# A change to a kernel

A Trainium2 kernel in raw Bass. Each change is traced through the code before it is run; then its result is given, and at the end why.

## The inputs

From the reference program:

~~~python
D_MODEL = 1024
BATCH = 1
SEQ = 256
DEPTH = 2
DEC_BATCH = 8
DEC_SEQ = 4
PAST_LEN = 1024
PAGE_SIZE = 128
HEAD_DIM = 64
ROT_DIM = HEAD_DIM // 4
ROPE_THETA = 500000.0
EPS = 1e-6
BLK = 128
NEG = -1e30
H_A = 8
Q_LORA = 384
KV_LORA = 256
NOPE_A = 64
ROPE_A = 32
V_A = 64
MLA_SCALE = (NOPE_A + ROPE_A) ** -0.5
H_B = 8
DIL_PATTERNS = ((128, 1), (512, 4), (2048, 16))
B_WINDOW = 2048
H_C = 16
KV_C = 4
C_WINDOW = 128
F_DENSE = 2816
N_EXPERTS = 8
TOP_K = 2
F_EXPERT = 3584
N_AB = (DEPTH + 1) // 2
N_C = DEPTH // 2
OFF_KV = Q_LORA
OFF_KR = Q_LORA + KV_LORA
OFF_B = Q_LORA + KV_LORA + ROPE_A
D_IN_AB = OFF_B + 3 * H_B * HEAD_DIM
D_CAT_AB = H_A * V_A + H_B * HEAD_DIM
D_QKV_C = (H_C + 2 * KV_C) * HEAD_DIM
kernel_name = 'hybrid_mla_dilated_swa_sink_moe_step'
F32 = jnp.float32
~~~

The reference program's inputs, by name, type and shape:

~~~text
x_prompt: float32 [1, 256, 1024]
x_sample: float32 [8, 4, 1024]
c_prompt: float32 [1, 1024]
c_sample: float32 [8, 1024]
cache_mla_ckv: float32 [1, 80, 128, 256]
cache_mla_krope: float32 [1, 80, 128, 32]
cache_b_k: float32 [1, 8, 1024, 8, 64]
cache_b_v: float32 [1, 8, 1024, 8, 64]
cache_c_k: float32 [1, 8, 128, 4, 64]
cache_c_v: float32 [1, 8, 128, 4, 64]
page_table: int32 [8, 8]
w_ada: float32 [2, 1024, 6144]
b_ada: float32 [2, 6144]
g_pre_mix: float32 [2, 1024]
g_post_mix: float32 [2, 1024]
g_pre_ffn: float32 [2, 1024]
g_post_ffn: float32 [2, 1024]
w_in_ab: float32 [1, 1024, 2208]
g_q_a: float32 [1, 384]
w_q_b: float32 [1, 384, 768]
g_kv_a: float32 [1, 256]
w_kv_b: float32 [1, 256, 8, 128]
w_out_ab: float32 [1, 1024, 1024]
w_ffd_in: float32 [1, 1024, 5632]
w_ffd_out: float32 [1, 2816, 1024]
w_qkv_c: float32 [1, 1024, 1536]
sinks_c: float32 [1, 16]
w_out_c: float32 [1, 1024, 1024]
w_router: float32 [1, 1024, 8]
b_router: float32 [1, 8]
w_moe_in: float32 [1, 8, 1024, 7168]
w_moe_out: float32 [1, 8, 3584, 1024]
~~~

## The kernel

This version passes the check below. Parts that the changes do not touch are left out, as marked.

~~~python
from contextlib import ExitStack
import numpy as np
import concourse.bass as bass
from concourse import mybir
F32 = mybir.dt.float32
I32 = mybir.dt.int32
U32 = mybir.dt.uint32
ALU = mybir.AluOpType
ACT = mybir.ActivationFunctionType
AX_X = mybir.AxisListType.X
D, P, KD = 1024, 128, 8
NTP, NB, TS = 256, 8, 4
NS = NB * TS
NT = NTP + NS
TILES = [(0, 128), (128, 128), (256, 32)]
# ... lines 16 to 19 left out
FD, NE, FE = 2816, 8, 3584
NFD, NFE = FD // P, FE // P
# ... lines 22 to 26 left out
MLA_SCALE = float(NOPE + RA) ** -0.5
HD_SCALE = float(HD) ** -0.5
EPS, NEG = 1e-6, -1e30
THETA = 500000.0
NARROW, EXTRA = 64, 16
# ... lines 32 to 37 stand in the diff
NMSLOT = 7
MIX = 14336
TAIL = NMSLOT * SLOT
BCOLS = 5 * 128
C_ID, C_ONE, C_UP, C_IC, C_I8 = 0, 128, 256, 384, 384 + PICK
C_RA = C_I8 + 8
C_RB = C_RA + 3 * 64
C_CM = C_RB + 3 * 32
C_EPS = C_CM + 128
NCST = C_EPS + 1
M_A, M_B, M_C, M_SB, M_NA, M_NB = 0, 384, 768, 1152, 1152 + BCOLS, 1152 + BCOLS + 256
# ... lines 49 to 90 left out
GROUPS = ("B", "A", "B", "A")
# ... lines 92 to 126 left out
    at, slot, before, arrived, total = {}, {}, {}, {}, [0] * NSLOT
    holds = [None] * NSLOT
    for n, (kind, j, dmas) in enumerate(plan):
        i = n if n < NSLOT else min(range(NSLOT), key=lambda i: done[holds[i]])
        before[n] = None if n < NSLOT else at[holds[i]]
# ... lines 132 to 145 left out
def build(nc, t_in, t_out):
    plan, at, slot, before, arrived = ring_plan()
# ... lines 148 to 155 left out
    with ctx:
        def sb(name, shape, dt=F32):
            return ctx.enter_context(nc.sbuf_tensor(name, shape, dt))
        def sem(name):
            return ctx.enter_context(nc.semaphore(name))
# ... lines 161 to 163 left out
        xT = sb("xT", [P, KD, NT])
        work = sb("work", [P, 3 * KD * NT])
        z = sb("z", [P, 6624])
        o_or_q = sb("o_or_q", [P, KD * NT])
# ... lines 168 to 170 left out
        coef = sb("coef", [P, 4, KD, 9])
        cst = sb("cst", [P, NCST])
# ... lines 173 to 185 left out
        ss = sb("ss", [P, 3, 6])
        hT = work[:, 0:2304].rearrange("p (k n) -> p k n", k=KD)
        fT = work[:, 2304:4608].rearrange("p (k n) -> p k n", k=KD)
        sq = work[:, 4608:6912].rearrange("p (k n) -> p k n", k=KD)
# ... lines 190 to 240 left out
        def wslot(c):
            n = slots[c % NMSLOT]
            return big[:, n * SLOT:n * SLOT + SLOT]
        act_a = z[:, 0:FCH * 256].rearrange("p (j n) -> p j n", j=FCH)
# ... lines 245 to 259 stand in the diff
        E_BANK = ((0, 1, 2, 1), (3, 1, 2, 1))
        G_BANK = (0, 1, 2)
# ... lines 262 to 265 left out
        gate = rt[:, 84:96].rearrange("p (t n) -> p t n", t=3)
        oh = rt[:, 96:144].rearrange("p (w t n) -> p w t n", w=2, t=3)
        mask = rt[:, 144:168].rearrange("p (t n) -> p t n", t=3)
        gates = rt[:, 168:195].rearrange("p (n t) -> p n t", t=3)
        posm = rt[:, 195:222].rearrange("p (n t) -> p n t", t=3)
        cur = rt[:, 222:228].rearrange("p (w t) -> p w t", w=2)
# ... lines 272 to 274 left out
        passes_i = rt[:, 267:268].bitcast(I32)
        silu_d = z[:, 22 * NT:23 * NT]
        ps = ctx.enter_context(nc.psum_tensor("ps", [P, 8 * 512], F32))
        def bank(i, n=512, at_=0, rows=P):
            return ps[0:rows, 512 * i + at_:512 * i + at_ + n]
        ident = cst[:, C_ID:C_ID + 128]
# ... lines 281 to 288 left out
        sq_done, sq_added, stat_done, std_done = sem("squares_done"), sem("squares_added"), sem("sums_done"), sem("std_done")
        h_part, h_done, x_upd = sem("h_before_shift"), sem("h_done"), sem("x_updated")
# ... lines 291 to 308 left out
        y_tp, y_cp, s_out = sem("y_transposed"), sem("y_copied"), sem("stored")
        s_out0 = sem("stored_layer0")
        s_out1 = sem("stored_layer1")
        chain_v = sem("vector_chain")
        htok_tp, htok_cp, lg_done, lg_cp = sem("htok_transposed"), sem("htok_copied"), sem("logits_done"), sem("logits_copied")
        ge_done, msk_done, pos_done, pass_rdy = sem("gate_exp_done"), sem("route_masks_done"), sem("positions_done"), sem("passes_ready")
        e_gu, e_si, e_act = sem("e_gate_up_done"), sem("e_silu_done"), sem("e_act_done")
# ... lines 316 to 328 stand in the diff
        s_tp, s_pcA, s_pcV = sem("group_probs_transposed"), sem("group_probsT_copied_act"), sem("group_probsT_copied_vec")
        s_pv, s_o, s_oc = sem("group_values_used"), sem("group_rows_done"), sem("group_rows_copied")
# ... lines 331 to 376 left out
            return copy(kcT_c[:, i, :, :], bank(b, 256).rearrange("p (j n) -> p j n", j=2))
        def copy_fill(copy, s, i, f, n):
# ... lines 379 to 384 stand in the diff
        for kind, j, _n in plan:
            g = j // 3
            used.append({
# ... lines 388 to 397 left out
        def _(sp):
# ... lines 399 to 415 left out
            def put(kind, j):
# ... lines 417 to 421 left out
                if kind == "in_ab":
                    c0, w = ((0, 384), (384, 288), (672, 512), (1184, 512), (1696, 512))[j]
# ... lines 424 to 478 left out
            def expert_loads(it, e):
# ... lines 480 to 495 left out
                for q in range(FCH):
# ... lines 497 to 499 left out
                    else:
                        sp.wait_ge(e_g, FCH * it + (j + 1))
                    put_out(q)
            def pass_body(it0):
                with sp.Fori(0, NE) as e:
                    expert_loads(it0 + e, e)
# ... lines 506 to 509 left out
            sp.wait_ge(pass_rdy, 1)
            npass = sp.value_load(passes_i[0:1, :], min_val=1, max_val=MAXPASS)
# ... lines 512 to 517 stand in the diff
            gp.dma_start(ptab[:, :], t_in["page_table"].rearrange("b g -> (b g)").rearrange("(a n) -> a n", a=1)).then_inc(s_pt, 16)
            gp.dma_start(gqkv[:, 0:QL], t_in["g_q_a"].broadcast_to([P, QL])).then_inc(s_ld, 16)
            gp.dma_start(gqkv[:, QL:QL + KV], t_in["g_kv_a"].broadcast_to([P, KV])).then_inc(s_ld, 16)
            gp.dma_start(sinks[:, :], t_in["sinks_c"].broadcast_to([P, HC])).then_inc(s_ld, 16)
            gp.dma_start(brout[:, :], t_in["b_router"].broadcast_to([P, NE])).then_inc(s_ld, 16)
            with nc.allow_non_contiguous_dma(reason="64 single values"):
                gp.dma_start(sinkr[:, :], t_in["sinks_c"].rearrange("a (h o) -> h a o", o=1).broadcast_to([HC, TS, 1])).then_inc(s_ld, 16)
            gp.dma_start(wrout[:, :, :], t_in["w_router"][0].rearrange("(k p) e -> p k e", p=P)).then_inc(s_ld, 16)
            gp.dma_start(kvb[:, :, :], t_in["w_kv_b"][0].rearrange("(c p) h n -> p c (h n)", p=P)).then_inc(s_ld, 16)
            gp.dma_start(msk, t_in["msk"][:, :]).then_inc(s_ld, 16)
            def store(dst, src, s):
                gp.dma_start(dst, src).then_inc(s, 16)
# ... lines 530 to 543 left out
            for g in range(2):
                if g:
                    gp.wait_ge(k_used, KT_AT[2])
                with gp.Fori(0, 4) as b:
                    for i in range(NPG):
                        page = gp.value_load(ptab[0:1, bass.ds(NPG * b + (4 * NPG * g + i), 1)], min_val=0, max_val=kr.shape[0] - 1)
                        gp.dma_start(krb[:, bass.ds(32 * b + 128 * i, 32)],
                                     kr[bass.ds(page, 1), :, :].rearrange("a s c -> (a s) c")).then_inc(s_kr, 16)
            gp.wait_ge(z_rdy, 11)
            gp.wait_ge(z_cp, 24)
            store(t_out["p_ck"][:, :], z_c[:, 1, 1024:1280], s_out1)
# ... lines 555 to 573 stand in the diff
            def landed(kind, j):
                pe.wait_ge(s_in[slot_of(kind, j)], arrived[at[(kind, j)]])
            def sums(n):
                if n % 2 or n == 0:
                    pe.wait_ge(sq_added, (n + 1) // 2 + 1)
                    mm(bank(7, NT), ones, sq[:, 0, :], start=True, stop=True).then_inc(stat_done, 1)
                    return
                for k in range(KD):
                    pe.wait_ge(sq_done, 8 * n + k + 1)
                    last = mm(bank(7, NT), ones, sq[:, k, :], start=(k == 0), stop=(k == KD - 1))
                last.then_inc(stat_done, 1)
# ... lines 585 to 1038 left out
            for t, (t0, n) in enumerate(TILES):
                for kk in range(2):
                    i = 2 * t + kk
                    if i >= 2:
                        pe.wait_ge(htok_cp, i - 1)
                    for k in range(4):
                        last = tp(bank(4 + i % 2, 128, 128 * k, n), hT[:, 4 * kk + k, t0:t0 + n], ident)
                    last.then_inc(htok_tp, 1)
            pe.wait_ge(msk_done, 1)
            for t in range(3):
                for tt in range(t + 1):
                    last = mm(bank(1, 8, 8 * t), cst[:, C_UP:C_UP + 128] if tt == t else ones, mask[:, tt, :],
                              start=(tt == 0), stop=(tt == t))
# ... lines 1052 to 1074 stand in the diff
                pe.wait_ge(e_act, NFE * it + (4 * j + 5))
                if j:
                    pe.wait_ge(e_tc, FCH * it + j)
# ... lines 1078 to 1080 left out
            def narrow_in(it, j, g, w):
                b = E_BANK[j % 2][0]
                if j >= 2 and g == 0:
                    pe.wait_ge(e_act, NFE * it + (4 * j - 3))
# ... lines 1085 to 1110 left out
            def ffn_in(it, cols):
                for j in range(FCH):
                    w = [wslot(2 * j + g).rearrange("p (k m) -> p k m", k=KD) for g in range(2)]
                    if cols:
                        weights_in(it, 2 * j)
                        weights_in(it, 2 * j + 1)
                        for i in range(4):
                            wide_in(it, j, i, w, cols)
                    else:
# ... lines 1120 to 1128 stand in the diff
                    w = wslot(q).rearrange("p (f m) -> p f m", f=4)
                    for i in range(4):
                        half, m = i // 2, i % 2
                        for d in range(2):
                            last = mm(ps[64 * d:64 * d + 64, 512 * 5:512 * 6], actT[:, q, 128 * m + 64 * half:128 * m + 64 * half + 64],
                                      w[:, i, 512 * d:512 * d + 512], start=(q == 0 and i == 0), stop=(q == FCH - 1 and i == 3))
# ... lines 1135 to 1215 stand in the diff
                        pe.br("first_done")
            def first_pass():
                pe.br_cond(**to_over(tokens_of(0), 0))
                for e in range(NE):
                    with nc.body(f"small{e}", valid_engines=[pe.engine]):
                        if e + 1 < NE:
                            tokens = tokens_of(e + 1)
                            ahead = pe.mark_branch_hint_location()
# ... lines 1224 to 1230 stand in the diff
                            pe.br("first_done").branch_hint(ahead)
                for e in range(NE):
                    with nc.body(f"over{e}", valid_engines=[pe.engine]):
                        hidden_copied(e, 0)
                        pe.br_cond(tokens_of(e) > P, on_true=f"most{e}", on_false=f"full{e}")
                    large(e, P, f"full{e}", f"over{e + 1}")
                for e in range(NE):
                    large(e, CAP, f"most{e}", f"past{e}")
                    if e + 1 < NE:
                        with nc.body(f"past{e}", valid_engines=[pe.engine]):
# ... lines 1241 to 1264 stand in the diff
                return nc.scalar.activation(out, in_, f, **kw)
            def fn_copy(out, in_):
                return fn(out, in_, ACT.Copy)
            def std(n):
                act.wait_ge(stat_done, n + 1)
                fn(rstd[:, :], bank(7, NT), ACT.Sqrt, scale=1.0 / D, bias=cst[:, C_EPS:C_EPS + 1]).then_inc(std_done, 1)
            def add_shift(n, l, w):
                for k in range(KD):
                    act.wait_ge(h_part, 9 * n + k + 2)
                    fn(hT[:, k, 0:NTP], hT[:, k, 0:NTP], ACT.Identity, bias=mod[:, l, 24 * w + k, 0:1]).then_inc(h_done, 1)
# ... lines 1275 to 1300 left out
            for j, w in enumerate((384, 288, 512, 512, 512)):
# ... lines 1302 to 1334 left out
                if j < 2:
                    act.wait_ge(z_cp, nz)
                    for t, (t0, n) in enumerate(TILES):
                        last = fn(ss[0:n, t, 2 + j:3 + j], ss[0:n, t, j:j + 1], ACT.Sqrt, scale=1.0 / (QL, KV)[j],
                                  bias=cst[0:n, C_EPS:C_EPS + 1])
# ... lines 1340 to 1417 left out
            def unit_out(u):
# ... lines 1419 to 1430 left out
                else:
                    for r in range(2):
                        for j in range(2):
                            c0 = 512 * out_bank(u) + 64 * j + 16 * (2 * j + r)
# ... lines 1435 to 1501 left out
            for j in range(3):
                for t, (t0, n) in enumerate(TILES):
# ... lines 1504 to 1520 left out
                    nz += 1
                    if nz - 15 <= NLATE:
# ... lines 1523 to 1528 stand in the diff
            act.wait_ge(s_out1, 4 * 16)
            for t, (t0, n) in enumerate(TILES):
                for kk in range(2):
                    i = 2 * t + kk
                    act.wait_ge(htok_tp, i + 1)
                    fn(htok[t][0:n, 512 * kk:512 * kk + 512], bank(4 + i % 2, 512, 0, n), ACT.Copy).then_inc(htok_cp, 1)
            act.wait_ge(lg_cp, 1)
            fn(gate[:, :, 1:2], gate[:, :, 0:1], ACT.Exp).then_inc(ge_done, 1)
            def gather_copy(idx):
# ... lines 1538 to 1587 stand in the diff
            nv = [0]
            def link(ins):
                nv[0] += 1
                ins.then_inc(chain_v, 1)
                dve.wait_ge(chain_v, nv[0])
            def sample(t, k0=0, k1=KD):
                return t[:, k0:k1, NTP:NT].rearrange("p k (b t) -> p k b t", t=TS)
            def per_batch(t):
                return t[:, :, 1:9].unsqueeze(3).broadcast_to([P, KD, NB, TS])
# ... lines 1597 to 1612 left out
            def add_square(n, k):
# ... lines 1614 to 1616 left out
                ins = V.tensor_tensor(sq[:, 0, :], sq[:, 0, :], sq[:, k, :], ALU.add)
# ... lines 1618 to 1621 left out
            def post_norm(n, m, w):
                g = coef[:, 2 * w + 1, :, :]
                for k in range(KD):
                    if m == 3:
                        dve.wait_ge(sq_done, 8 * n + k + 1)
                    else:
                        dve.wait_ge(f_cp, 8 * m + k + 1)
                    add_square(n, k)
                    V.tensor_scalar(fT[:, k, 0:NTP], fT[:, k, 0:NTP], g[:, k, 0:1], None, ALU.mult)
                    last = V.tensor_tensor(fT[:, k, NTP:NT].rearrange("p (b t) -> p b t", t=TS),
                                           fT[:, k, NTP:NT].rearrange("p (b t) -> p b t", t=TS),
                                           g[:, k, 1:9].unsqueeze(2).broadcast_to([P, NB, TS]), ALU.mult)
                link(last)
                dve.wait_ge(std_done, n + 1)
                link(V.reciprocal(rinv[:, :], rstd[:, :]))
                base = nv[0]
                def scaled(k):
                    nv[0] += 1
                    V.tensor_tensor(fT[:, k, :], fT[:, k, :], rinv[:, :], ALU.mult).then_inc(chain_v, 1)
                scaled(0)
                for k in range(KD):
                    if k + 1 < KD:
                        scaled(k + 1)
                    dve.wait_ge(chain_v, base + k + 1)
                    V.tensor_tensor(xT[:, k, :], xT[:, k, :], fT[:, k, :], ALU.add).then_inc(x_upd, 1)
# ... lines 1647 to 1918 left out
            for p0, p1 in ((NS, 64), (64, P)):
                V.memset(o_or_q[p0:p1, 0:D], 0.0)
            V.memset(oh, 0.0)
# ... lines 1922 to 1930 stand in the diff
            link(last)
            for t, (t0, n) in enumerate(TILES):
# ... lines 1933 to 1945 left out
            link(last)
            V.tensor_tensor(mask, oh[:, 0, :, :], oh[:, 1, :, :], ALU.add).then_inc(msk_done, 1)
            dve.wait_ge(ge_done, 1)
# ... lines 1949 to 1958 stand in the diff
                                        op0=ALU.add, op1=ALU.mult))
            link(V.tensor_scalar(posm[:, 0:NE, :].rearrange("p n t -> p t n"), pm_t, -1.0, None, ALU.add))
            link(V.tensor_reduce(passes, bank(1, 8, 24), AX_X, ALU.max))
            for q in range(1, MAXPASS):
                V.tensor_scalar(cnt[:, q:q + 1], passes, float(CAP * q), None, ALU.is_gt)
            V.memset(cnt[:, MAXPASS:MAXPASS + 1], 1.0)
            link(V.memset(cnt[:, 0:1], 0.0))
# ... lines 1966 to 2039 stand in the diff
        "w_in_ab", "g_q_a", "w_q_b", "g_kv_a", "w_kv_b", "w_out_ab", "w_ffd_in", "w_ffd_out", "w_qkv_c", "sinks_c",
        "w_out_c", "w_router", "b_router", "w_moe_in", "w_moe_out"]
_OUTS = [("y_prompt", (NTP, D), (1, NTP, D)), ("y_sample", (NS, D), (NB, TS, D)),
# ... lines 2043 to 2048 left out
def kernel(**inputs):
# ... lines 2050 to 2052 left out
    arrays, t_in, t_out = {}, {}, {}
    cst, msk = shape_constants()
    for name, a in [(n, inputs[n]) for n in _INS] + [("cst", cst), ("msk", msk)]:
        a = np.ascontiguousarray(a)
        arrays[f"in_{name}"] = a
        t_in[name] = nc.dram_tensor(f"in_{name}", a.shape, mybir.dt.from_np(a.dtype), kind="ExternalInput").ap()
    for name, shape, _ in _OUTS:
        t_out[name] = nc.dram_tensor(f"out_{name}", shape, F32, kind="ExternalOutput").ap()
# ... lines 2061 to 2063 left out
~~~

## The check

Each version is built for the chip and then run in the instruction-level simulator with its race detector on. The run must end, and the outputs must be finite and agree with the reference within bounds. A version can fail by a data race, a semaphore race, a deadlock, NaN or inf, wrong values, a read of memory that it has not written, or a refusal by the build. The simulator fills memory that was never written with NaN and refuses most reads of bytes that still belong to an earlier tile.

## Change 1, to the kernel above

~~~diff
--- before.py
+++ after.py
@@ -32,6 +32,8 @@
 CAP = P + EXTRA
 MAXPASS = -(-NT // CAP)
 PICK = CAP + P
+ROWS = CAP * MAXPASS
+STORES = 7
 FCH = FE // 512
 SLOT = 4096
 NSLOT = 4
@@ -245,15 +247,26 @@
         act_b = z[:, FCH * 256:FCH * (256 + 3 * CAP)].rearrange("p (j i n) -> p j i n", j=FCH, i=3)
         a_at = FCH * (256 + 3 * CAP)
         actT = z[:, a_at:a_at + FCH * 256].rearrange("p (j n) -> p j n", j=FCH)
-        oeT = z[:, a_at:a_at + KD * CAP].rearrange("p (k n) -> p k n", k=KD)
         tail = big[:, TAIL:NSLOT * SLOT + MIX]
         hsel = tail[:, 0:KD * CAP].rearrange("p (k n) -> p k n", k=KD)
-        putT = [tail[:, KD * CAP:KD * CAP + NT], tail[0:EXTRA, KD * CAP + NT:KD * CAP + 2 * NT]]
+        place_at = KD * CAP
+        dprod = tail[:, place_at:place_at + 48].rearrange("p (w t n) -> p w t n", w=2, t=3)
+        dpos = tail[:, place_at + 48:place_at + 72].rearrange("p (t n) -> p t n", t=3)
+        destf = tail[:, place_at + 72:place_at + 78].rearrange("p (w t) -> p w t", w=2)
+        dest = tail[:, place_at + 80:place_at + 86].bitcast(I32)
+        offf = tail[0:1, place_at + 96:place_at + 136].rearrange("p (w n) -> p w n", w=5)
+        offs = tail[0:1, place_at + 144:place_at + 168].bitcast(I32)
         rt = tail[:, KD * CAP + 2 * NT:2048]
         sil = [gqkv[:, 0:256], gqkv[:, 256:512]]
-        otok = [work[:, 0:512], work[:, 512:1024], work[0:EXTRA, 1024:2048]]
-        rest_rows, rest_put = work[:, 1024:2048], tail[:, KD * CAP + NT:KD * CAP + 2 * NT]
-        gpl = work[:, 2 * D:2 * D + 2]
+        o_half = [work[:, 0:512], work[:, 512:1024]]
+        o_rest = work[:, 1024:1280]
+        zeros = work[:, 2304:3328]
+        xtk = work[:, 2304:3328]
+        post_last = o_or_q[:, D + 3 * PICK:D + 3 * PICK + KD * NS].rearrange("p (k n) -> p k n", k=KD)
+        xtk_rest = work[0:EXTRA, 3328:4352]
+        r_at = [[wslot(0)[:, 2048 * t + 1024 * w:2048 * t + 1024 * w + D] for w in range(2)] for t in range(2)]
+        r_at.append([wslot(1)[:, 1024 * w:1024 * w + D] for w in range(2)])
+        x_last, squares = wslot(1)[0:NS, 2048:3072], wslot(1)[:, 3072:4096]
         cnt_i = work[0:1, 2 * D + 8:2 * D + 16].bitcast(I32)
         htok = [work[:, 4608:4608 + D], work[:, 4608 + D:4608 + 2 * D], o_or_q[:, 0:D]]
         pick = o_or_q[:, D:D + 3 * PICK].rearrange("p (t n) -> p t n", t=3)
@@ -316,13 +329,14 @@
         e_in = [sem(f"expert_weights_in{i}") for i in range(NMSLOT)]
         e_g, e_o = sem("e_gate_weights_used"), sem("e_out_weights_used")
         e_t, e_tc = sem("e_act_turned"), sem("e_act_turned_copied")
-        e_oeA, e_oeV, e_tp = sem("e_outT_copied_act"), sem("e_outT_copied_vec"), sem("e_out_tokens_ready")
+        e_tok, e_st = sem("e_tokens_loaded"), sem("e_rows_stored")
+        s_zero, z_set, s_place = sem("rows_cleared"), sem("zeros_set"), sem("tokens_placed")
+        dest_rdy, off_rdy = sem("places_ready"), sem("store_offsets_ready")
+        s_back = [sem(f"rows_back{t}") for t in range(3)]
+        y_g, y_f, y_q, y_s, y_xs = (sem("y_first_scaled"), sem("y_mixed"), sem("y_squared"), sem("y_std"), sem("y_last_x_copied"))
         e_ocA, e_ocV = sem("e_out_copied_act"), sem("e_out_copied_vec")
-        e_cb, e_add = sem("combine_done"), sem("combine_added")
         e_pick, e_gat, e_gcpA, e_gcpV = sem("pick_ready"), sem("gathered"), sem("gather_copied_act"), sem("gather_copied_vec")
-        e_ptp, e_pcp = sem("put_transposed"), sem("put_copied")
         chain_e = sem("vector_chain_experts")
-        rest_zero = sem("rest_rows_cleared")
         k_used, s_kr = sem("key_tile_used"), sem("rope_keys_loaded")
         s_new, s_ncp = sem("new_token_scores_done"), sem("new_token_scores_copied")
         s_mx, s_ex, s_rl = sem("group_max_done"), sem("group_exp_done"), sem("group_sum_inverted")
@@ -379,6 +393,8 @@
             kb = kbuf[(KT_AT[s] + i) % 2]
             w = 128 if GROUPS[s] == "A" and f == 2 else 512
             return copy(kb[:, 512 * f:512 * f + w], bank(5 + n % 3, w))
+        xe = nc.dram_tensor("expert_tokens", ((NE + 1) * ROWS, D), F32, kind="Internal").ap()
+        ye = nc.dram_tensor("expert_rows", (NE * ROWS + P, D), F32, kind="Internal").ap()
         block = ctx.enter_context(nc.Block())
         unit_at = {unit: u for u, unit in enumerate(units)}
         used = []
@@ -512,6 +528,10 @@
             with sp.If(npass > 1):
                 with sp.Fori(1, npass) as p_:
                     pass_body(NE * p_)
+            for t, (t0, n) in enumerate(TILES):
+                sp.wait_ge(y_cp, t + 1)
+                out = t_out["y_prompt"][t0:t0 + n, :] if t < 2 else t_out["y_sample"][:, :]
+                sp.dma_start(out, r_at[t][1][0:n, :]).then_inc(s_out, 16)
         @block.gpsimd
         def _(gp):
             nc.gpsimd.memset(wukT[64:128, :, :], 0.0).then_inc(w_zero, 1)
@@ -555,19 +575,57 @@
             store(t_out["p_cv"][:, :], z_c[:, 1, 1280:1536], s_out1)
             store(t_out["s_ck"][:, :], z_c[0:NS, 2, 1024:1280], s_out1)
             store(t_out["s_cv"][:, :], z_c[0:NS, 2, 1280:1536], s_out1)
-            gp.wait_ge(htok_tp, 6)
-            gp.wait_ge(lg_done, 1)
-            nc.gpsimd.memset(rest_rows, 0.0)
-            nc.gpsimd.memset(rest_put, 0.0).then_inc(rest_zero, 1)
-            for kk in range(2):
-                cols = slice(512 * kk, 512 * kk + 512)
-                gp.wait_ge(y_cp, 3 * kk + 3)
-                for t in range(2):
-                    store(t_out["y_prompt"][128 * t:128 * t + 128, cols], htok[t][:, cols], s_out)
-                store(t_out["y_sample"][:, cols], htok[2][0:NS, cols], s_out)
+            nc.gpsimd.memset(zeros, 0.0).then_inc(z_set, 1)
+            gp.wait_ge(z_set, 1)
+            every = xe.rearrange("(r p) d -> p r d", p=96)
+            for i in range(0, 27, 9):
+                gp.dma_start(every[:, i:i + 9, :], zeros[0:96, :].unsqueeze(1).broadcast_to([96, 9, D])).then_inc(s_zero, 16)
+            gp.wait_ge(s_zero, 3 * 16)
+            def rows_at(i):
+                return bass.IndirectOffsetOnAxis(ap=i, axis=0)
+            gp.wait_ge(htok_cp, 6)
+            gp.wait_ge(dest_rdy, 1)
+            for t, (t0, n) in enumerate(TILES):
+                for w in range(2):
+                    gp.indirect_dma_start(xe[:, :], rows_at(dest[0:n, 3 * w + t:3 * w + t + 1]), htok[t][0:n, :], None).then_inc(s_place, 16)
+            gp.wait_ge(s_place, 6 * 16)
+            gp.wait_ge(off_rdy, 1)
+            def tokens_in(row):
+                gp.dma_start(xtk, xe[bass.ds(row, P), :]).then_inc(e_tok, 16)
+                gp.dma_start(xtk_rest, xe[bass.ds(row + P, EXTRA), :]).then_inc(e_tok, 16)
+            def rows_out(row, row1, col1, row2):
+                gp.dma_start(ye[bass.ds(row, 64), 0:512], o_half[0][0:64, :]).then_inc(e_st, 16)
+                gp.dma_start(ye[bass.ds(row1, 64), bass.ds(col1, 512)], o_half[0][64:128, :]).then_inc(e_st, 16)
+                gp.dma_start(ye[bass.ds(row2, P), 512:1024], o_half[1]).then_inc(e_st, 16)
+                for c in range(4):
+                    gp.dma_start(ye[bass.ds(row + P, EXTRA), 256 * c:256 * c + 256], o_rest[32 * c:32 * c + EXTRA, :]).then_inc(e_st, 16)
+            def offset(i, most):
+                return gp.value_load(offs[0:1, i:i + 1], min_val=0, max_val=most)
+            for e in range(NE):
+                gp.wait_ge(e_gat, e + 1)
+                tokens_in((e + 1) * ROWS)
+                row1, col1, row2 = offset(e, NE * ROWS - 64), offset(NE + e, 512), offset(2 * NE + e, NE * ROWS)
+                gp.wait_ge(e_ocA, e + 1)
+                gp.wait_ge(e_ocV, e + 1)
+                rows_out(e * ROWS, row1, col1, row2)
+            npass = gp.value_load(passes_i[0:1, :], min_val=1, max_val=MAXPASS)
+            with gp.If(npass > 1):
+                gp.wait_ge(e_gat, NE + 1)
+                tokens_in(CAP)
+                with gp.Fori(0, NE) as e:
+                    gp.wait_ge(e_gat, e + (NE + 2))
+                    tokens_in((e + 1) * ROWS + CAP)
+                    gp.wait_ge(e_ocA, e + (NE + 1))
+                    gp.wait_ge(e_ocV, e + (NE + 1))
+                    rows_out(e * ROWS + CAP, e * ROWS + (CAP + 64), 0, e * ROWS + CAP)
+            gp.wait_ge(e_st, 16 * STORES * NE * npass)
+            gp.wait_ge(s_out0, 8 * 16)
+            for t, (t0, n) in enumerate(TILES):
+                for w in range(2):
+                    gp.indirect_dma_start(r_at[t][w][0:n, :], None, ye[:, :], rows_at(dest[0:n, 3 * w + t:3 * w + t + 1])).then_inc(s_back[t], 16)
             gp.wait_ge(s_out0, 8 * 16)
             gp.wait_ge(s_out1, 4 * 16)
-            gp.wait_ge(s_out, 6 * 16)
+            gp.wait_ge(s_out, 3 * 16)
         @block.tensor
         def _(pe):
             mm, tp = nc.tensor.matmul, nc.tensor.transpose
@@ -1052,23 +1110,20 @@
             for tt in range(3):
                 last = mm(bank(1, 8, 24), ones, mask[:, tt, :], start=(tt == 0), stop=(tt == 2))
             last.then_inc(pos_done, 1)
-            def gather(idx, tokens_ready=False):
+            def gather(idx):
                 pe.wait_ge(e_pick, idx)
                 for k in range(KD):
                     for t, (t0, n) in enumerate(TILES):
                         last = mm(bank(G_BANK[k // 3], CAP, CAP * (k % 3)), htok[t][:, 128 * k:128 * k + 128],
                                   pick[:, t, 0:CAP], start=(t == 0), stop=(t == 2))
-                        if tokens_ready and k == 0 and t == 0:
-                            last.then_inc(e_tp, 1)
                 last.then_inc(e_gat, 1)
-            def turn_choice(it, cols):
-                pe.wait_ge(e_add, NE * it + 2)
-                for b, c0, c in ((5, 0, P), (6, P, EXTRA))[:-(-cols // P)] if cols else ((5, CAP, P),):
-                    for t, (t0, n) in enumerate(TILES):
-                        tp(bank(b, n, t0, c), pick[0:n, t, c0:c0 + c], ident[0:n, 0:n])
-                    for t, (t0, n) in enumerate(TILES):
-                        last = mm(bank(b, 1, 300, c), pick[:, t, c0:c0 + c], cur[:, 1, t:t + 1], start=(t == 0), stop=(t == 2))
-                last.then_inc(e_ptp, 1)
+            def turn_tokens(idx):
+                pe.wait_ge(e_tok, 32 * (idx - 1))
+                for k in range(KD):
+                    tp(bank(k // 4, P, 128 * (k % 4)), xtk[:, 128 * k:128 * k + 128], ident)
+                for k in range(KD):
+                    last = tp(bank(2, EXTRA, EXTRA * k), xtk_rest[:, 128 * k:128 * k + 128], ident[0:EXTRA, 0:EXTRA])
+                last.then_inc(e_gat, 1)
             def weights_in(it, c):
                 pe.wait_ge(e_in[c % NMSLOT], 48 * it + 16 * (c // NMSLOT + 1))
             def act_turn(it, j):
@@ -1120,9 +1175,12 @@
                         for g in range(2):
                             weights_in(it, 2 * j + g)
                             narrow_in(it, j, g, w[g])
-                    if j == 2:
-                        turn_choice(it, cols)
-            def narrow_out(it):
+            def halves_copied(it, again):
+                if again:
+                    pe.wait_ge(e_ocA, it)
+                    pe.wait_ge(e_ocV, it)
+            def narrow_out(it, idx, again):
+                halves_copied(it, again)
                 for q in range(FCH):
                     weights_in(it, 2 * FCH + q)
                     pe.wait_ge(e_tc, FCH * it + (q + 1))
@@ -1135,81 +1193,51 @@
                     last.then_inc(e_o, 1)
                     if q == 0:
                         act_turn(it, FCH - 1)
-            def wide_out(it, cols):
+                    if q == 2:
+                        pe.wait_ge(e_act, NFE * it + (NFE + 4))
+                        turn_tokens(idx)
+            def wide_out(it, idx, again, cols):
                 pe.wait_ge(e_act, NFE * it + (NFE + 4))
+                halves_copied(it, again)
                 for q in range(FCH):
                     weights_in(it, 2 * FCH + q)
                     w = wslot(q).rearrange("p (f m) -> p f m", f=4)
                     for i in range(4):
                         act = act_b[:, q, i - 1, 0:cols] if i else act_a[:, q, 0:cols]
-                        for k in range(KD):
-                            last = mm(bank(5 + k // 3, cols, CAP * (k % 3)), w[:, i, 128 * k:128 * k + 128], act,
-                                      start=(q == 0 and i == 0 and k % 3 == 0), stop=(q == FCH - 1 and i == 3),
-                                      skip_group_check=True)
-                        if q == 0 and i == 0:
+                        first, final = q == 0 and i == 0, q == FCH - 1 and i == 3
+                        for d in range(2):
+                            last = mm(bank(5 + d), act[:, 0:P], w[:, i, 512 * d:512 * d + 512], start=first, stop=final)
+                        if first:
                             last.then_inc(e_t, 1)
+                        for c in range(4 if cols > P else 0):
+                            last = mm(ps[32 * c:32 * c + EXTRA, 512 * 7:512 * 7 + 256], act[:, P:CAP], w[:, i, 256 * c:256 * c + 256],
+                                      start=first, stop=final)
                     last.then_inc(e_o, 1)
-            def out_transposes(it, cols):
-                pe.wait_ge(e_oeA, it + 1)
-                pe.wait_ge(e_oeV, it + 1)
-                for k in range(KD):
-                    last = tp(bank(5 + k // 4, 128, 128 * (k % 4)), oeT[:, k, 0:P], ident)
-                for k in range(KD if cols > P else 0):
-                    last = tp(bank(3 + k // 4, 128, 128 * (k % 4), EXTRA), oeT[:, k, P:CAP], ident)
-                last.then_inc(e_tp, 1)
-            def combine(it, cols):
-                pe.wait_ge(e_ocA, it + 1)
-                pe.wait_ge(e_ocV, it + 1)
-                for i, k in enumerate((0, 4, 1, 5, 2, 6, 3, 7)):
-                    if i >= 3:
-                        pe.wait_ge(e_add, NE * it + i)
-                    out = bank((5, 6, 7)[i % 3], NT)
-                    d = k // 4
-                    c0 = 128 * (k % 4)
-                    if cols:
-                        last = mm(out, otok[d][:, c0:c0 + 128], putT[0], start=True, stop=cols <= P)
-                        if cols > P:
-                            last = mm(out, rest_rows[:, 128 * k:128 * k + 128], rest_put, start=False, stop=True)
-                    else:
-                        last = mm(out, otok[0][64 * d:64 * d + 64, c0:c0 + 128], putT[0][64 * d:64 * d + 64, :], start=True, stop=True)
-                    last.then_inc(e_cb, 1)
-            def body(it, p_, cols):
+                    if q == 2:
+                        turn_tokens(idx)
+            def body(it, p_, cols, again=True):
                 ffn_in(it, cols)
-                pe.wait_ge(e_pcp, it + 1)
                 if cols:
-                    wide_out(it, cols)
+                    wide_out(it, it + p_ + 2, again, cols)
                 else:
-                    narrow_out(it)
-                gather(it + p_ + 2, not cols)
-                if cols:
-                    out_transposes(it, cols)
-                combine(it, cols)
+                    narrow_out(it, it + p_ + 2, again)
             def tokens_of(e):
                 return pe.value_load(cnt_i[0:1, bass.ds(e, 1)], min_val=0, max_val=NT)
             def hidden_copied(it, p_):
                 pe.wait_ge(e_gcpA, it + p_ + 1)
                 pe.wait_ge(e_gcpV, it + p_ + 1)
-            def expert(it, e, p_):
-                hidden_copied(it, p_)
-                tokens = tokens_of(e)
-                with pe.If(tokens > p_ * CAP + NARROW):
-                    with pe.If(tokens <= p_ * CAP + P):
-                        body(it, p_, P)
-                    with pe.Else():
-                        body(it, p_, CAP)
-                with pe.Else():
-                    body(it, p_, 0)
             def to_over(tokens, e):
                 return dict(cond=tokens > NARROW, on_true=f"over{e}", on_false=f"small{e}")
-            def pass_body(it0, p_):
+            def second_pass():
                 with pe.Fori(0, NE) as e:
-                    expert(it0 + e, e, p_)
+                    hidden_copied(NE + e, 1)
+                    body(NE + e, 1, CAP)
             def large(e, cols, name, next_large):
                 with nc.body(name, valid_engines=[pe.engine]):
                     if e + 1 < NE:
                         tokens = tokens_of(e + 1)
                         ahead = pe.mark_branch_hint_location()
-                    body(e, 0, cols)
+                    body(e, 0, cols, e > 0)
                     if e + 1 < NE:
                         pe.br_cond(tokens <= NARROW, on_true=f"small{e + 1}", on_false=next_large).branch_hint(ahead)
                     else:
@@ -1224,7 +1252,7 @@
                         else:
                             ahead = pe.mark_branch_hint_location()
                         hidden_copied(e, 0)
-                        body(e, 0, 0)
+                        body(e, 0, 0, e > 0)
                         if e + 1 < NE:
                             pe.br_cond(**to_over(tokens, e + 1)).branch_hint(ahead)
                         else:
@@ -1241,24 +1269,34 @@
                             pe.br(f"over{e + 1}")
                 nc.switch_bb("first_done")
             pe.wait_ge(pass_rdy, 1)
-            pe.wait_ge(rest_zero, 1)
             gather(1)
             first_pass()
             npass = pe.value_load(passes_i[0:1, :], min_val=1, max_val=MAXPASS)
             with pe.If(npass > 1):
-                with pe.Fori(1, npass) as p_:
-                    pe.wait_ge(e_gcpA, 9 * p_)
-                    pe.wait_ge(e_gcpV, 9 * p_)
-                    gather(9 * p_ + 1)
-                    pass_body(NE * p_, p_)
-            pe.wait_ge(e_add, 64 * npass + 2)
-            sums(7)
-            for kk in range(2):
-                pe.wait_ge(x_upd, 24 + 4 * kk + 4)
-                for t, (t0, n) in enumerate(TILES):
-                    for k in range(4):
-                        last = tp(bank(3 * kk + t, 128, 128 * k, n), xT[:, 4 * kk + k, t0:t0 + n], ident)
-                    last.then_inc(y_tp, 1)
+                pe.wait_ge(e_gcpA, NE + 1)
+                pe.wait_ge(e_gcpV, NE + 1)
+                turn_tokens(NE + 2)
+                second_pass()
+            pe.wait_ge(e_gcpA, (NE + 1) * npass)
+            pe.wait_ge(e_gcpV, (NE + 1) * npass)
+            pe.wait_ge(e_tc, FCH * NE * npass)
+            for t in range(2):
+                for k in range(KD):
+                    last = tp(bank(2 * t + k // 4, 128, 128 * (k % 4)), xT[:, k, 128 * t:128 * t + 128], ident)
+                last.then_inc(y_tp, 1)
+            pe.wait_ge(e_ocA, NE * npass)
+            pe.wait_ge(e_ocV, NE * npass)
+            for k in range(KD):
+                last = tp(bank(4 + k // 4, 128, 128 * (k % 4), NS), xT[:, k, NTP:NT], ident)
+            last.then_inc(y_tp, 1)
+            for k in range(KD):
+                last = mm(bank(6 + k // 4, 128, 128 * (k % 4)), coef[:, 3, k, 0:1].broadcast_to([P, P]), ident, start=True, stop=True)
+            last.then_inc(y_tp, 1)
+            pe.wait_ge(y_xs, 1)
+            pe.wait_ge(off_rdy, 2)
+            for k in range(KD):
+                last = mm(bank(4 + k // 4, 128, 128 * (k % 4), NS), post_last[:, k, :], ident, start=True, stop=True)
+            last.then_inc(y_tp, 1)
         @block.scalar
         def _(act):
             def fn(out, in_, f, **kw):
@@ -1523,6 +1561,7 @@
                         late_copy(20 + nz - 16)
             t_copies(act, fn_copy, True, T_1, len(t_dst))
             attention1()
+            act.wait_ge(s_zero, 3 * 16)
             f_out(2, 5)
             x_squares(2)
             add_shift(3, 1, 1)
@@ -1538,50 +1577,53 @@
                 act.wait_ge(e_gat, idx)
                 fn(hsel[:, 0:3, :], bank(G_BANK[0], 3 * CAP).rearrange("p (k n) -> p k n", k=3), ACT.Copy)
                 fn(hsel[:, 6:8, :], bank(G_BANK[2], 2 * CAP).rearrange("p (k n) -> p k n", k=2), ACT.Copy).then_inc(e_gcpA, 1)
-            def expert(it, p_):
+            def tokens_copy(idx):
+                act.wait_ge(e_gat, idx)
+                fn(hsel[:, 0:4, 0:P], bank(0).rearrange("p (k n) -> p k n", k=4), ACT.Copy).then_inc(e_gcpA, 1)
+            def expert(it, p_, again=True):
                 for j in range(FCH):
-                    if j == 3:
-                        act.wait_ge(e_ptp, it + 1)
-                        for w, c in enumerate((P, EXTRA)):
-                            fn(putT[w], bank(5 + w, NT, 0, c), ACT.Copy)
-                            last = fn(gpl[0:c, w:w + 1], bank(5 + w, 1, 300, c), ACT.Copy)
-                        last.then_inc(e_pcp, 1)
                     for i, b in enumerate(E_BANK[j % 2]):
                         w = CAP if i else 256
                         act.wait_ge(e_gu, NFE * it + (4 * j + i + 1))
                         act.wait_ge(e_act, NFE * it + (4 * j + i + 3))
                         fn(sil[i % 2][:, 0:w], bank(b, w), ACT.Silu).then_inc(e_si, 1)
+                tokens_copy(it + p_ + 2)
                 act.wait_ge(e_o, FCH * it + (FCH + NMSLOT))
-                fn(oeT[:, 0:3, :], bank(5, 3 * CAP).rearrange("p (k n) -> p k n", k=3), ACT.Copy)
-                fn(oeT[:, 6:8, :], bank(7, 2 * CAP).rearrange("p (k n) -> p k n", k=2), ACT.Copy).then_inc(e_oeA, 1)
-                act.wait_ge(e_pcp, it + 1)
-                act.wait_ge(e_tp, it + 1)
-                fn(otok[0], bank(5), ACT.Copy, scale=gpl[:, 0:1])
-                fn(otok[2][:, 0:512], bank(3, 512, 0, EXTRA), ACT.Copy, scale=gpl[0:EXTRA, 1:2]).then_inc(e_ocA, 1)
-                gather_copy(it + p_ + 2)
-            def pass_body(it0, p_):
+                if again:
+                    act.wait_ge(e_st, 16 * STORES * it)
+                fn(o_half[0], bank(5), ACT.Copy)
+                fn(o_rest, bank(7, 256), ACT.Copy).then_inc(e_ocA, 1)
+            def second_pass():
                 with act.Fori(0, NE) as e:
-                    expert(it0 + e, p_)
+                    expert(NE + e, 1)
             def first_pass():
                 for e in range(NE):
-                    expert(e, 0)
+                    expert(e, 0, e > 0)
             gather_copy(1)
             first_pass()
             act.wait_ge(pass_rdy, 1)
             npass = act.value_load(passes_i[0:1, :], min_val=1, max_val=MAXPASS)
             with act.If(npass > 1):
-                with act.Fori(1, npass) as p_:
-                    gather_copy(9 * p_ + 1)
-                    pass_body(NE * p_, p_)
-            act.wait_ge(e_add, 64 * npass + 2)
-            for k in range(KD):
-                fn(sq[:, k, :], fT[:, k, :], ACT.Square).then_inc(sq_done, 1)
-            std(7)
-            for i in range(6):
-                kk, t = i // 3, i % 3
+                tokens_copy(NE + 2)
+                second_pass()
+            act.wait_ge(y_tp, 3)
+            fn(x_last, ps[0:NS, 512 * 4:512 * 6], ACT.Copy).then_inc(y_xs, 1)
+            def first_scaled(t):
                 n = TILES[t][1]
-                act.wait_ge(y_tp, i + 1)
-                fn(htok[t][0:n, 512 * kk:512 * kk + 512], bank(i, 512, 0, n), ACT.Copy).then_inc(y_cp, 1)
+                act.wait_ge(s_back[t], 32)
+                fn(r_at[t][0][0:n, :], r_at[t][0][0:n, :], ACT.Copy, scale=gate[0:n, t, 2:3]).then_inc(y_g, 1)
+            def root(t):
+                n = TILES[t][1]
+                act.wait_ge(y_f, t + 1)
+                fn(squares[0:n, :], r_at[t][0][0:n, :], ACT.Square, accum_out=ss[0:n, t, 0:1]).then_inc(y_q, 1)
+                act.wait_ge(y_q, t + 1)
+                fn(ss[0:n, t, 1:2], ss[0:n, t, 0:1], ACT.Sqrt, scale=1.0 / D, bias=cst[0:n, C_EPS:C_EPS + 1]).then_inc(y_s, 1)
+            first_scaled(0)
+            first_scaled(1)
+            root(0)
+            first_scaled(2)
+            root(1)
+            root(2)
         @block.vector
         def _(dve):
             V = nc.vector
@@ -1922,9 +1964,7 @@
             V.memset(gate, 0.0)
             V.memset(posm, -1.0)
             V.memset(topf, 0.0)
-            V.memset(gates, 0.0).then_inc(e_add, 2)
             V.memset(cnt, 0.0).then_inc(e_act, 4)
-            link(V.memset(fT, 0.0))
             dve.wait_ge(lg_done, 1)
             for t, (t0, n) in enumerate(TILES):
                 last = V.tensor_tensor(logit[0:n, t, :], bank(0, 8, 8 * t, n), brout[0:n, :], ALU.add)
@@ -1949,10 +1989,6 @@
             link(V.tensor_scalar(gate[:, :, 2:3], gate[:, :, 1:2], 1.0, None, ALU.add))
             link(V.reciprocal(gate[:, :, 2:3], gate[:, :, 2:3]))
             link(V.tensor_tensor(gate[:, :, 3:4], gate[:, :, 2:3], gate[:, :, 1:2], ALU.mult))
-            for w in range(2):
-                last = V.tensor_tensor(oh[:, w, :, :], oh[:, w, :, :], gate[:, :, 2 + w:3 + w].broadcast_to([P, 3, NE]), ALU.mult)
-            link(last)
-            link(V.tensor_tensor(gates[:, 0:NE, :].rearrange("p n t -> p t n"), oh[:, 0, :, :], oh[:, 1, :, :], ALU.add))
             dve.wait_ge(msk_done, 1)
             dve.wait_ge(pos_done, 1)
             link(V.scalar_tensor_tensor(out=pm_t, in0=bank(1, 24).rearrange("p (t n) -> p t n", t=3), scalar=1.0, in1=mask,
@@ -1966,74 +2002,91 @@
             link(V.tensor_reduce(passes, cnt[:, 1:MAXPASS + 1], AX_X, ALU.add))
             V.tensor_copy(cnt_i, bank(1, 8, 24, 1))
             V.tensor_copy(passes_i, passes).then_inc(pass_rdy, 1)
-            ne = [0]
-            def elink(ins, base):
-                ne[0] += 1
-                ins.then_inc(chain_e, 1)
-                dve.wait_ge(chain_e, base + ne[0])
-            def choose(e, gathered, turned, base):
-                if gathered is not None:
-                    dve.wait_ge(e_gat, gathered)
-                    dve.wait_ge(e_ptp, turned)
-                V.tensor_copy(cur[:, 0:1, :], posm[:, bass.ds(e, 1), :])
-                elink(V.tensor_copy(cur[:, 1:2, :], gates[:, bass.ds(e, 1), :]), base)
+            def choose_first():
+                link(V.tensor_copy(cur[:, 0:1, :], posm[:, 0:1, :]))
                 for t in range(3):
                     last = V.tensor_scalar(pick[:, t, :], iota_c, cur[:, 0, t:t + 1], None, ALU.is_equal)
                 last.then_inc(e_pick, 1)
+            def places():
+                each = cst[:, C_I8:C_I8 + 8].unsqueeze(1).broadcast_to([P, 3, NE])
+                link(V.scalar_tensor_tensor(out=dpos, in0=each, scalar=float(ROWS), in1=bank(1, 24).rearrange("p (t n) -> p t n", t=3),
+                                            op0=ALU.mult, op1=ALU.add))
+                for w in range(2):
+                    last = V.tensor_tensor(dprod[:, w, :, :], oh[:, w, :, :], dpos, ALU.mult)
+                link(last)
+                link(V.tensor_reduce(destf, dprod, AX_X, ALU.add))
+                V.tensor_copy(dest, destf.rearrange("p w t -> p (w t)")).then_inc(dest_rdy, 1)
+                over, base, row1, col1, row2 = (offf[:, i, :] for i in range(5))
+                V.tensor_scalar(over, bank(1, 8, 24, 1), float(NARROW), None, ALU.is_gt)
+                link(V.tensor_scalar(base, cst[0:1, C_I8:C_I8 + 8], float(ROWS), None, ALU.mult))
+                V.scalar_tensor_tensor(out=row1, in0=over, scalar=64.0, in1=base, op0=ALU.mult, op1=ALU.add)
+                V.tensor_scalar(col1, over, -512.0, 512.0, ALU.mult, ALU.add)
+                link(V.scalar_tensor_tensor(out=row2, in0=base, scalar=float(-NE * ROWS), in1=over, op0=ALU.add, op1=ALU.mult))
+                link(V.tensor_scalar(row2, row2, float(NE * ROWS), None, ALU.add))
+                V.tensor_copy(offs, offf[:, 2:5, :].rearrange("p w n -> p (w n)")).then_inc(off_rdy, 1)
+                V.tensor_copy(post_last.rearrange("p k (b t) -> p k b t", t=TS), per_batch(coef[:, 3, :, :])).then_inc(off_rdy, 1)
             def gather_copy(idx):
                 dve.wait_ge(e_gat, idx)
                 V.tensor_copy(hsel[:, 3:6, :], bank(G_BANK[1], 3 * CAP).rearrange("p (k n) -> p k n", k=3)).then_inc(e_gcpV, 1)
-            def expert(it, e, p_, base):
+            def tokens_copy(idx):
+                dve.wait_ge(e_gat, idx)
+                V.tensor_copy(hsel[:, 4:8, 0:P], bank(1).rearrange("p (k n) -> p k n", k=4))
+                V.tensor_copy(hsel[:, :, P:CAP], bank(2, KD * EXTRA).rearrange("p (k n) -> p k n", k=KD)).then_inc(e_gcpV, 1)
+            def expert(it, p_, again=True):
                 def turned_copy(j):
                     dve.wait_ge(e_t, FCH * it + (j + 1))
                     V.tensor_copy(actT[:, j, :], bank(4, 256)).then_inc(e_tc, 1)
                 for j in range(FCH):
                     if j:
                         turned_copy(j - 1)
-                    if j == 4:
-                        choose(e + 1, it + p_ + 1, it + 1, base)
                     for i, b in enumerate(E_BANK[j % 2]):
                         w = CAP if i else 256
                         dve.wait_ge(e_si, NFE * it + (4 * j + i + 1))
                         out = act_b[:, j, i - 1, :] if i else act_a[:, j, :]
                         V.tensor_tensor(out, bank(b, w, 256), sil[i % 2][:, 0:w], ALU.mult).then_inc(e_act, 1)
                 turned_copy(FCH - 1)
+                tokens_copy(it + p_ + 2)
                 dve.wait_ge(e_o, FCH * it + (FCH + NMSLOT))
-                V.tensor_copy(oeT[:, 3:6, :], bank(6, 3 * CAP).rearrange("p (k n) -> p k n", k=3)).then_inc(e_oeV, 1)
-                dve.wait_ge(e_pcp, it + 1)
-                dve.wait_ge(e_tp, it + 1)
-                V.tensor_scalar(otok[1], bank(6), gpl[:, 0:1], None, ALU.mult)
-                V.tensor_scalar(otok[2][:, 512:1024], bank(4, 512, 0, EXTRA), gpl[0:EXTRA, 1:2], None, ALU.mult).then_inc(e_ocV, 1)
-                gather_copy(it + p_ + 2)
-                for i, k in enumerate((0, 4, 1, 5, 2, 6, 3, 7)):
-                    dve.wait_ge(e_cb, NE * it + (i + 1))
-                    V.tensor_tensor(fT[:, k, :], bank((5, 6, 7)[i % 3], NT), fT[:, k, :], ALU.add).then_inc(e_add, 1)
-            def pass_body(it0, p_, base):
+                if again:
+                    dve.wait_ge(e_st, 16 * STORES * it)
+                V.tensor_copy(o_half[1], bank(6)).then_inc(e_ocV, 1)
+            def second_pass():
                 with dve.Fori(0, NE) as e:
-                    ne[0] = 0
-                    expert(it0 + e, e, p_, base + e)
-                assert ne[0] == 1
+                    expert(NE + e, 1)
             def first_pass():
                 for e in range(NE):
-                    expert(e, e, 0, 1)
-            ne[0] = 0
-            choose(0, None, None, 0)
+                    expert(e, 0, e > 0)
+            choose_first()
+            places()
             gather_copy(1)
-            ne[0] = 0
             first_pass()
             dve.wait_ge(pass_rdy, 1)
             npass = dve.value_load(passes_i[0:1, :], min_val=1, max_val=MAXPASS)
             with dve.If(npass > 1):
-                with dve.Fori(1, npass) as p_:
-                    dve.wait_ge(e_pick, 9 * p_)
-                    ne[0] = 0
-                    base = 10 * p_ - 1
-                    elink(V.tensor_scalar(posm[:, :, :], posm[:, :, :], float(-CAP), None, ALU.add), base)
-                    choose(0, 9 * p_, 8 * p_, base)
-                    gather_copy(9 * p_ + 1)
-                    pass_body(NE * p_, p_, 10 * p_ + 1)
-            dve.wait_ge(e_add, 64 * npass + 2)
-            post_norm(7, 3, 1)
+                tokens_copy(NE + 2)
+                second_pass()
+            def mixed(t):
+                n = TILES[t][1]
+                dve.wait_ge(s_back[t], 32)
+                dve.wait_ge(y_g, t + 1)
+                V.scalar_tensor_tensor(out=r_at[t][0][0:n, :], in0=r_at[t][1][0:n, :], scalar=gate[0:n, t, 3:4], in1=r_at[t][0][0:n, :],
+                                       op0=ALU.mult, op1=ALU.add).then_inc(y_f, 1)
+            def normed(t):
+                n = TILES[t][1]
+                f, y = r_at[t][0][0:n, :], r_at[t][1][0:n, :]
+                dve.wait_ge(y_s, t + 1)
+                link(V.reciprocal(ss[0:n, t, 2:3], ss[0:n, t, 1:2]))
+                dve.wait_ge(y_tp, 5 if t == 2 else 4)
+                c = ps[0:n, 512 * 4:512 * 6] if t == 2 else ps[0:n, 512 * 6:512 * 8]
+                link(V.scalar_tensor_tensor(out=f, in0=f, scalar=ss[0:n, t, 2:3], in1=c, op0=ALU.mult, op1=ALU.mult))
+                x = x_last if t == 2 else ps[0:n, 1024 * t:1024 * t + 1024]
+                V.tensor_tensor(y, f, x, ALU.add).then_inc(y_cp, 1)
+            mixed(0)
+            mixed(1)
+            normed(0)
+            mixed(2)
+            normed(1)
+            normed(2)
     return nc
 _INS = ["x_prompt", "x_sample", "c_prompt", "c_sample", "cache_mla_ckv", "cache_mla_krope", "cache_b_k", "cache_b_v",
         "cache_c_k", "cache_c_v", "page_table", "w_ada", "b_ada", "g_pre_mix", "g_post_mix", "g_pre_ffn", "g_post_ffn",
~~~

### Trace

1. The hunks in order.
- Constants: `ROWS = CAP * MAXPASS` = 144·2 = 288, `STORES = 7`.
- Views: `oeT`, `putT`, `otok` go. `dest`, `offs` and their scratch come into `tail`; `o_half`, `o_rest`, `zeros`, `xtk`, `xtk_rest` into `work`; `r_at`, `x_last`, `squares` into weight slots; `post_last` into `o_or_q`.
- Semaphores: `e_add`, `e_cb`, `e_ptp`, `e_pcp`, `e_tp`, `rest_zero` go; `e_tok`, `e_st`, `dest_rdy`, `off_rdy` and the `y_*` set come.
- DRAM: `xe` (2592 rows), `ye` (2432 rows).
- SP: final y stores. GpSimd: clearing, scatter, row loads, row stores, row fetch.
- PE: `turn_tokens` on banks 0-2, `wide_out` with tokens on partitions in banks 5-7, new tail on banks 0-7.
- ACT: wait on `s_zero`, new `expert`, scaling and root.
- DVE: gate products removed, `choose_first`, `places`, `tokens_copy`, `mixed`, `normed`.

2. `tail` layout. `place_at` = 8·144 = 1152, and the new views end at 1152+168 = 1320. `rt` starts at 1152+576 = 1728, so they are disjoint. `hsel` ends at 1152. In `o_or_q`, `pick` ends at 1024+816 = 1840 and `post_last` at 2096, below 2304. In `work`, `o_rest` ends at 1280, `cnt_i` sits at 2056-2063, `xtk` at 2304-3327, `xtk_rest` up to 4351 and `htok` from 4608. These close.

3. Clearing of `xe`. 2592/96 = 27 rows per partition, in three DMAs of 9. The memset is followed by `gp.wait_ge(z_set, 1)`, and the DMAs total 48 on `s_zero`, waited in full. `zeros` shares bytes with `fT`; ACT waits for 48 before `f_out(2, 5)`. Every padding row is written before a load. Closed as far as printed.

4. Scatter. Does each token get a unique row? `pm_t` adds 1 to bank 1 under the mask and `posm` subtracts 1, so bank 1 holds the zero-based position. `dpos` is `ROWS` times the `C_I8` entry plus that position; the values of `C_I8` stand in left-out lines. With 0..7, rows reach at most 7·288+287 = 2303. The two choices name different experts, so no destination repeats. The Trainium skill's DMA page demands unique scatter indices, which holds. `htok_cp` 6 and `dest_rdy` 1 order the sources.

5. Load counts. `turn_tokens(idx)` waits `32 * (idx - 1)`. For it=0, idx=2 and 32 is reached by the load after `e_gat` 1. For it=7, idx=9 and 256 is the eighth load, rows 2304-2447. In the second pass, idx=10 waits 288, the load of `CAP`; it=8 has idx=11 and waits 320; the last has idx=18 and waits 544, the seventeenth load. Its rows end at 2304+144+144 = 2592, exactly the size. Overwriting `xtk` waits for the previous `e_gat`. No deadlock here.

6. Output banks. Wide: `bank(5 + d)` takes 128 tokens × 512 columns; the 16 remaining tokens take bank 7 at partitions 0, 32, 64 and 96, each 256 columns. Those are separate quadrants, so each `start=first` clears its own zero region. Two bank-5/6 groups lie in separate banks. Before reuse, `halves_copied(it, again)` waits `e_ocA` and `e_ocV` at `it`: 1 for it=1, 8 for it=8. Closed. At q=2, banks 0-2 are rewritten after `e_act` reaches 28·it+32, which covers the last multiply. Closed.

7. Store offsets. Over 64 tokens: row1 = base+64, col1 = 0, row2 = base. At most 64: row1 = base, col1 = 512, row2 = 2304, the spare 128 rows. That matches the narrow layout, where partitions 64-127 of bank 5 hold columns 512-1023. Seven stores give 112 per expert, and ACT and DVE wait `16 * STORES * it` before rewriting. Closed.

8. Order of `choose_first()`, `places()`, `gather_copy(1)` on DVE. `choose_first` ends with `last.then_inc(e_pick, 1)`. Only afterwards does `places` issue
`V.scalar_tensor_tensor(out=dpos, in0=each, ..., in1=bank(1, 24)...)` and, after four links,
`V.tensor_scalar(over, bank(1, 8, 24, 1), float(NARROW), None, ALU.is_gt)`.
What does PE do at that moment? It passes `pe.wait_ge(pass_rdy, 1)`, already incremented before `choose_first`, then `gather(1)` waits `pe.wait_ge(e_pick, idx)` with idx=1. Nothing else stands before its matmuls.

9. Which banks does `gather(1)` write? `bank(G_BANK[k // 3], CAP, CAP * (k % 3))` with `G_BANK = (0, 1, 2)`. k=0,1,2 go to bank 0, nine matmuls. k=3 goes to bank 1, columns 0-143, on all 128 partitions, with `start=(t == 0)`. The `dpos` read covers bank 1 columns 0-23 and the `over` read covers columns 24-31 of partition 0. The bytes overlap.

10. Does another edge order them? The removed `rest_zero` wait concerned GpSimd only. `dest_rdy` and `off_rdy` 1 are waited by GpSimd, and PE waits for `off_rdy` only in the tail. `chain_v` is waited by DVE alone. `hidden_copied(0, 0)` needs `gather_copy(1)`, which DVE issues after `places`, but it comes after `gather(1)` has written. So both reads are unordered with the bank 1 writes. The earlier readers, `pm_t`, `passes` and `cnt_i`, precede `e_pick`; in the old code nothing read bank 1 positions after that point.

11. Time, as a cross-check. Nine fp32 matmuls precede the bank 1 write, while the `over` read follows four waited DVE operations, so an actual overlap or overwrite is likely. The PSUM page of the Trainium skill says TensorE write against VectorE read in one bank and quadrant at once raises `PSUM_COLLISION`, since hardware does not arbitrate. The missing edge exists on every schedule.

12. The tail. Banks 0-3 wait for `(NE + 1) * npass` copies, 9 or 18, and for `e_tc`; banks 4-7 wait for `e_ocA` and `e_ocV`. `y_tp` runs 1, 2, 3 (sample x), 4 (coefficients), 5 (sample coefficients, after `y_xs`). DVE waits 4 or 5 fittingly. The row fetches wait for all of `e_st`. The formula f·rinv·coef + x agrees with `post_norm`. No fault.

13. Ranking. The bank 1 race is met before the first expert and is certain as a missing order. Corrupted `offs` or `dest` values would be its consequence, seen only later. The forecast is a data race on PSUM bank 1 between the DVE reads in `places` and the `gather(1)` matmuls.

Verdict before the run: it fails with a data race (chance of passing: 5 in 100).

### Result

The version failed with a data race.

~~~text
PsumBankConflict: PSUM bank conflict (core 0): PE WRITE(ps) and the earlier DVE READ(ps) both use PSUM bank 1, partitions 0-31, and nothing orders them: the earlier instruction is DVE instruction #795 and engine PE is only synchronized with DVE instructions through #794.
Prior Instruction I-24297 : DVE TensorScalarPtr out=[dt.float32@big_set+29872:[[30720, 128], [1, 24]]] in=[dt.float32@cst_set+656:[[1081, 128], [0, 3], [1, 8]], 288, dt.float32@ps_set+512:[[4096, 128], [1, 24]]] op0=AluOpType.mult reverse0=False op1=AluOpType.add reverse1=False apply_transpose=False is_tensor_scalar_addr=False is_scalar_tensor_tensor=True is_tensor_tensor_scan=False negate_second_output=False  update:S[vector_chain]++1
Current Instruction I-6787 :  PE Matmult out=[dt.float32@ps_set+512:[[4096, 128], [1, 144]]] in=[dt.float32@o_or_q_set+1024:[[2304, 128], [1, 144]], dt.float32@work_set+4992:[[6912, 128], [1, 128]]] start_tensor_calc=True stop_tensor_calc=False tile_size=(128, 128) tile_position=(0, 0) 
~~~

## Trying a fix

Steps 8 to 10 found this fault. DVE #795, the `dpos` `scalar_tensor_tensor`, reads `ps_set+512`, bank 1, and PE is ordered only through #794, the last `pick` comparison. PE I-6787 is the `k == 3`, `t == 0` matmul of `gather(1)`. `e_pick` has to follow both reads in `places`.

~~~diff
--- before.py
+++ after.py
@@ -2057,6 +2057,6 @@
                 for e in range(NE):
                     expert(e, 0, e > 0)
+            places()
             choose_first()
-            places()
             gather_copy(1)
             first_pass()
~~~

With `places()` first, `e_pick` rises after the `dpos` and `over` reads, both of which are followed by waited links. The wait in `gather(1)` then covers them. `places` needs nothing from `choose_first`, `chain_v` keeps its running count, and the only waits in `places`, behind which `e_pick` now stands, are on `chain_v` for DVE's own instructions, so no cycle arises. The remaining risk is a second fault that the first hid: in the new row stores, the PSUM written-bits of banks 6 and 7 in narrow experts, or the tail. Chance of passing: 77 in 100.

The patched version passed the check.

The pass confirms that raising `e_pick` after both bank 1 reads closes the race and that no second fault stood behind it in the simulator; the patched version was not run on a chip. The patch cures the fault. It orders more than the two reads need: `gather(1)` now also waits behind the rest of `places`, down to the `post_last` copy, and that overlap is given up. The try's "has to follow" is too strong: by the printed code, `pe.wait_ge(off_rdy, 1)` before `gather(1)` would also order both reads, because that increment sits on a later DVE instruction in `places`; this form was not run. No other printed place needs mending.

## Why change 1 failed

The rule is on the Trainium skill's PSUM page: a TensorE write and a VectorE read in one bank and quadrant have to be ordered, and the hardware does not arbitrate. The original kernel also read bank 1 (`pm_t`, `passes`, `cnt_i`), but before the first `e_pick` increment, so PE's wait covered those reads.

On a chip. The failing version is exposed too: a collision or overwritten positions, hence wrong `dest` or `offs`. Whether the accesses actually meet in time is not run.

The trace in hindsight. Steps 8 to 10 decided it: they found the late reads, the bank 1 write of `gather(1)`, and no edge between them. The message names the first of the two reads.

Step 8 is false in "after four links": from `dpos` to `over` there are three, on `dpos`, on the second `dprod` and on `destf`. Step 11 repeats it with "four waited DVE operations"; three is right.

Step 11's "an actual overlap or overwrite is likely" was a guess; the result shows only the missing order. Step 4 rested on `C_I8` values in left-out lines. The patched version changes only the order of the two calls, so its pass supports the load counts of step 5, the store offsets of step 7 and the tail of step 12 as they stand, in the simulator and for the inputs of the check only. Whether those inputs reach a second pass is not shown.

To carry over. When a change adds a late read of a PSUM bank, list the next access to the same quadrants of that bank by another engine, and check that at least one wait in front of it is met only after the new read has completed.
